# A change to a kernel

A Trainium2 kernel in raw Bass. Each change is traced through the code before it is run; then its result is given, and at the end why.

## The inputs

From the reference program:

~~~python
D_MODEL = 1024
BATCH = 1
SEQ = 256
DEPTH = 1
N_MEM = 256
EPS = 1e-6
MLSTM_HEADS = 4
MLSTM_HEAD_DIM = D_MODEL // MLSTM_HEADS
MLSTM_DIM = MLSTM_HEADS * MLSTM_HEAD_DIM
MLSTM_CHUNK = 128
CONV_WIDTH = 4
SGU_GROUPS = 8
SGU_GROUP_DIM = D_MODEL // SGU_GROUPS
SGU_DIM = SGU_GROUPS * SGU_GROUP_DIM
SGU_CHUNK = 128
N_BRANCH = 2
IN_WIDTHS = (2 * MLSTM_DIM, MLSTM_DIM, MLSTM_DIM, MLSTM_HEADS, MLSTM_HEADS, SGU_DIM, SGU_DIM, N_BRANCH * D_MODEL)
IN_DIM = sum(IN_WIDTHS)
SPLIT_POINTS = tuple(int(s) for s in np.cumsum(IN_WIDTHS)[:-1])
XATTN_HEADS = 4
XATTN_HEAD_DIM = D_MODEL // XATTN_HEADS
XATTN_DIM = XATTN_HEADS * XATTN_HEAD_DIM
MOE_GROUPS = 4
EXPERTS_PER_GROUP = 8
N_EXPERTS = MOE_GROUPS * EXPERTS_PER_GROUP
MOE_TOPK = 2
EXPERT_FF = D_MODEL // 2
MOE_BLOCK = 128
GRID_W = 64
CTX_LEN = 256
D_HYENA = 512
HYENA_ORDER = 2
FILTER_EMB = 33
FILTER_WIDTH = 64
FILTER_TARGET = 1e-2
FAST_DECAY_PCT = 0.3
SLOW_DECAY_PCT = 1.5
N_HEADS = 4
HEAD_DIM = 64
def setup_inputs(seed=0):
    out = dict(first_inputs(seed))
    for name, value in second_inputs(seed + 1).items():
        if name != "x":
            out[name + "_2"] = value
    return out
def setup_inputs(seed=0):
    import zlib
    import numpy as np
    out = dict(_drawn_inputs(seed))
    spreads = {}
    factors = {'norm_mix_g': 3.42,
     'b_gate': 8.0,
     'conv_b': 48.899,
     'mh_norm_g': 4.691,
     'sgu_norm_g': 5.064,
     'b_s': 4.104,
     'norm_x_g': 7.07,
     'norm_mem_g': 8.0,
     'b_rg': 64.0,
     'b_re': 37.744,
     'norm_f_g': 8.532,
     'b_ada_2': 3.325,
     'g_mix_post_2': 34.407,
     'g_ffn_pre_2': 2.725,
     'g_ffn_post_2': 36.074,
     'hy_conv_b_2': 28.69,
     'hy_f_b1_2': 18.183,
     'hy_f_b2_2': 19.125,
     'hy_f_b3_2': 4.639,
     'hy_f_freq_2': 25.343,
     'lambda_q1_2': 3.177,
     'lambda_k1_2': 170.824,
     'att_subln_g_2': 39.624,
     'norm_moe_g': 8.0,
     'w_rg': 3.051,
     'w_re': 3.004,
     'w1': 2.82,
     'g_mix_pre_2': 2.772,
     'hy_f_w1_2': 3.161,
     'hy_f_w2_2': 2.89,
     'hy_f_w3_2': 3.025,
     'lambda_q2_2': 8.0,
     'lambda_k2_2': 64.0}
    for name, (base, spread) in spreads.items():
        noise = np.random.default_rng([zlib.crc32(name.encode()), seed]).standard_normal(out[name].shape)
        drawn = base * np.exp(spread * noise) if base else spread * noise
        out[name] = __import__('jax').numpy.asarray(drawn.astype(out[name].dtype))
    for name, factor in factors.items():
        out[name] = (out[name] * factor).astype(out[name].dtype)
    return out
~~~

## The kernel

This version passes the check below. Parts that the changes do not touch are left out, as marked.

~~~python
from contextlib import ExitStack
import concourse.bass as bass
from concourse import mybir
ALU = mybir.AluOpType
ACT = mybir.ActivationFunctionType
AX_X = mybir.AxisListType.X
F32 = mybir.dt.float32
F32R = mybir.dt.float32r
I32 = mybir.dt.int32
P = 128
D = 1024
KD = D // P
N = 256
# ... lines 14 to 24 left out
DHY = 512
# ... lines 26 to 36 left out
SHEET1 = [("norm_mix_g", 8), ("norm_x_g", 8), ("norm_mem_g", 8), ("norm_moe_g", 8), ("conv_w", 64),
          ("conv_b", 16), ("c_2", 8), ("c_ctx_2", 8)]
# ... lines 39 to 46 left out
S1, S1_ROWS = spans(SHEET1)
S2, S2_ROWS = spans(SHEET2)
def weight_units(w):
# ... lines 50 to 55 left out
        add(name, (lambda u, k=view.shape[1], n=view.shape[2]: u[:, 0:k * n].rearrange("p (k n) -> p k n", k=k), view))
# ... lines 57 to 62 left out
    def ada_units(a, b):
        for j in range(a, b):
            whole(f"ada{j}", cols(w["w_ada_2"][0], 512 * j))
# ... lines 66 to 80 left out
    before = len(units)
# ... lines 82 to 98 left out
def two_blocks(nc, w, out):
# ... lines 100 to 106 left out
    with ExitStack() as ctx:
# ... lines 108 to 122 left out
        before = sb("before", [P, P])
# ... lines 124 to 128 left out
        cols1 = sb("cols1", [P, P])
# ... lines 130 to 151 left out
        qkT = tiles(0, 16, N)
# ... lines 153 to 193 left out
        UT = tiles(9216, NT, 3 * DHY)
# ... lines 195 to 197 left out
        Z = tiles(3072, NT, DHY)
# ... lines 199 to 217 left out
        mix_parts = split_tiles(14336, 12288)
        gate_parts = split_tiles(2048, 4096)
        mem_parts = split_tiles(14336, 8192)
        mixer2_parts = [split_tiles(10240, 0)[0], [arena_parts[:, o:o + 4 * N].rearrange("p (k n) -> p k n", k=4) for o in (9216, 3072)]]
        ff_parts = split_tiles(2048, 12288)
        featT = work[0:33, 0:N]
        fw1 = work[0:33, 256:320]
        fw2 = work[0:64, 320:384]
        hid1 = work[0:64, 384:640]
        hid65 = work[0:65, 384:640]
        hidt = arena[0:64, 13312:13568]
        def ada_parts(j):
            base = 3072 if j < 4 else 12288 if j < 7 else 9216
            return at(base + 512 * (j % 2), 512)
        bank_full = [sem(f"bank_full{b}") for b in range(8)]
        part_read = sem("part_read")
        high_ready, low_ready = sem("high_ready"), sem("low_ready")
        act_high, act_low = sem("act_high"), sem("act_low")
        bank_free = [sem(f"bank_free{b}") for b in range(8)]
        unit_loaded = [sem(f"unit_loaded{r}") for r in range(R + 1)]
        act_chain, dve_chain, pool_chain = sem("act_chain"), sem("dve_chain"), sem("pool_chain")
        s = {}
# ... lines 240 to 246 stand in the diff
        def moe_sems(tag):
            m = {n: sem(f"{tag}_{n}") for n in (
                "sel", "gate", "gathered", "gated", "upped", "turned", "down", "scattered",
                "xg", "gt", "h13", "sil", "hid", "y0", "y1", "acc")}
            m["loaded"] = [sem(f"{tag}_loaded{r}") for r in range(R + 1)]
            return m
        moe = moe_sems("moe")
        block = ctx.enter_context(nc.Block())
        def moe_slot(u):
            return (N_BEFORE + u) % R if u < R else R
        def reach(eng, which, value):
            if not (isinstance(value, int) and value == 0):
                eng.wait_ge(which, value)
        def pass_program(eng, settle, experts):
            experts(0, 0, 0, True)
            experts(0, 0, 0, False)
            with eng.Fori(1, PAIRS) as i:
                experts(i, i, 2 * i, False)
            settle(1)
            eng.wait_ge(s["count_ready"], 1)
            most = eng.value_load(count_i[0:1, 0:1], min_val=0, max_val=N)
            with eng.If(most > C):
# ... lines 269 to 272 left out
        def chained(eng, chain):
            count = {}
            def did(ins, on=None, hold=True):
                which, value = on if isinstance(on, tuple) else (chain if on is None else on, None)
                ins.then_inc(which, 1)
                if value is None:
                    value = count[id(which)] = count.get(id(which), 0) + 1
                if hold:
                    eng.wait_ge(which, value)
# ... lines 282 to 287 left out
        def full(eng, name):
            b, n = JOB[name]
            eng.wait_ge(bank_full[b], n + 1)
            return PS[b]
        def emptied(eng, *names):
            for name in names:
                b, n = JOB[name]
                eng.wait_ge(bank_free[b], n + 1)
        def jobs_of(tag, a, b=None, between="_"):
# ... lines 297 to 300 left out
        def _(pe):
# ... lines 302 to 319 left out
            def split_product(name, acts, jobs):
                i = SLOT[name]
                low = ring_parts[:, i % R, :].rearrange("p (k n) -> p k n", k=KD)
                banks = [take(job) for job, _ in jobs]
# ... lines 324 to 350 left out
            def split_tokens(tag, name, acts):
                split_product(name, acts, [(f"{tag}_{t}", [(0, 512, t, 0)]) for t in range(NT)])
            def split_features(tag, name, acts):
                split_product(name, acts, [(f"{tag}_{c}", [(j * N, N, None, (2 * c + j) * P) for j in range(2)]) for c in range(2)])
            def turn(names, src, hats=None, tiles_of=range(NT)):
                for t in tiles_of:
                    n = 2 * t
                    if hats is not None:
                        pe.wait_ge(s["norm_hat"], hats + t + 1)
                    for g in range(src.shape[2] // 512):
                        ps = take(names[n])
                        for j in range(4):
                            mm = pe.transpose(ps[:, j * P:(j + 1) * P], src[:, t, (4 * g + j) * P:(4 * g + j + 1) * P], ident[:])
                        give(names[n], mm)
                        n += 1
            def token_major(tag, lhs, wts, kn, t_list=(0, 1)):
                for t in t_list:
                    ps = take(f"{tag}_{t}")
                    for k in range(kn):
                        mm = pe.matmul(ps[:], lhs[:, k, t * P:(t + 1) * P], wts[:, k, :], start=(k == 0), stop=(k == kn - 1))
                    give(f"{tag}_{t}", mm)
            def feature_major(tag, acts, wts, kn, n_chunks):
                for c in range(0, n_chunks, 2):
                    ps = take(f"{tag}_{c // 2}")
# ... lines 375 to 378 left out
                    give(f"{tag}_{c // 2}", mm)
# ... lines 380 to 384 left out
            def ada_part(j):
                if j == 0:
                    pe.wait_ge(s["silu_c"], 2)
                    pe.wait_ge(s["pick_ready"], 1)
                wts = unit(f"ada{j}", KD, 512)
# ... lines 390 to 408 left out
            for j in range(4):
                split_features(f"qk{j}", f"in{j}", mix_parts)
                if j != 1:
                    continue
                pe.wait_ge(s["misc_in"], 48)
# ... lines 414 to 426 left out
            for i, src in enumerate((rows[0:H, 3, 0:N], rows[0:H, 3, N:2 * N])):
                for t in range(NT):
                    mm = pe.transpose(ps[:, (2 * i + t) * H:(2 * i + t + 1) * H], src[:, t * P:(t + 1) * P], ident[0:H, 0:H])
            give("ifcols", mm)
            def scores(h):
# ... lines 432 to 434 left out
                if h == 0:
                    pe.wait_ge(s["qk_ready"], 8)
                ps = take(f"s{h}")
                for c0, c1, st, t0 in ((0, 256, 0, 0), (256, 384, 1, P)):
                    for j in range(2):
                        mm = pe.matmul(ps[:, c0:c1], qkT[:, 8 + 2 * h + j, st * P:(st + 1) * P], qkT[:, 2 * h + j, t0:N],
# ... lines 441 to 545 left out
            for h in range(H):
# ... lines 547 to 551 left out
                pe.wait_ge(s["p_ready"], 2 * (h + 1))
# ... lines 553 to 729 left out
            pe.wait_ge(s["rope_done"], 4)
# ... lines 731 to 747 left out
            def gate_half(n):
                j, t, half = 2 + n // 4, n // 2 % 2, n % 2
                name = f"gg{j}_{t}"
# ... lines 751 to 802 left out
            for t in range(NT):
                accs = [take(f"dn{half}_{t}") for half in range(2)]
                for f in range(FC):
                    wts = unit(f"dn{f // 4}", min(4, FC - 4 * (f // 4)), D)
                    for half in range(2):
                        mm = pe.matmul(accs[half][:], ffT[:, f, t * P:(t + 1) * P], wts[:, f % 4, half * 512:(half + 1) * 512],
                                       start=(f == 0), stop=(f == FC - 1))
                        if f == FC - 1:
                            give(f"dn{half}_{t}", mm)
# ... lines 812 to 820 left out
        def _(dve):
            did = chained(dve, dve_chain)
            inverses, lows, act_lows = [0], [0], [0]
            def split_low(count=4):
                for _ in range(count):
                    n = lows[0]
                    lows[0] += 1
                    if n // 4 < len(SPLIT):
                        src, low, high = quarter(n)
                        dve.wait_ge(high_ready, n + 1)
                        if SPLIT[n // 4] in WHOLE_READ:
                            full(dve, WHOLE_READ[SPLIT[n // 4]])
                        dve.tensor_tensor(low, src, high, ALU.subtract).then_inc(low_ready, 1)
# ... lines 834 to 838 left out
            def inverse_rms():
                n = inverses[0]
                inverses[0] += 1
                dve.wait_ge(s["norm_rms"], n + 1)
                did(dve.reciprocal(msq[:, n, 1:2], msq[:, n, 0:1]))
                return msq[:, n, 1:2]
            def hat(dst, src, tiles_of=range(NT)):
                for t in tiles_of:
                    inv = inverse_rms()
                    did(dve.tensor_scalar(dst[:, t, :], src[:, t, :], inv, None, ALU.mult), s["norm_hat"])
            def turned_by_gain(names, dst, gain):
                for i, name in enumerate(names):
                    t, g = divmod(i, 2)
                    ps = full(dve, name)
                    did(dve.tensor_tensor(dst[:, 4 * g:4 * g + 4, t * P:(t + 1) * P], ps[:].rearrange("p (k n) -> p k n", k=4),
                                          gain[:, 4 * g:4 * g + 4].unsqueeze(2).broadcast_to([P, 4, P]), ALU.mult),
                        free(name), hold=False)
            def col1(name):
                o, n = S1[name]
                return cols1[:, o:o + n]
            def col2(name):
                o, n = S2[name]
                return cols2[:, o:o + n]
            dve.wait_ge(s["consts"], 9)
            full(dve, "sheet1")
            did(dve.tensor_copy(cols1[:], PS[JOB["sheet1"][0]][:, 0:P]), free("sheet1"))
            dve.wait_ge(s["x_in"], 16)
            hat(hat0, x)
            turned_by_gain([f"mixT{i}" for i in range(4)], actT, col1("norm_mix_g"))
            split_activations(mix_parts)
# ... lines 869 to 882 stand in the diff
                                                     in1=dst[:, sh:N], op0=ALU.mult, op1=ALU.add), free(name) if last else None)
            split_low()
            for j in range(4):
                convolve(j)
                split_low(2)
            irow, t1, t2 = rows[0:H, 3, 0:N], rows[0:H, 3, N:2 * N], rows[0:H, 3, 2 * N:3 * N]
            lrow = rows[0:H, 3, 3 * N:4 * N]
            ps = full(dve, "if")
            dve.wait_ge(s["misc_in"], 48)
            did(dve.tensor_scalar(irow, ps[0:H, 0:N], bif[:, 0:1], None, ALU.add))
            did(dve.tensor_scalar(t1, ps[0:H, N:2 * N], bif[:, 1:2], None, ALU.add), free("if"))
            did(dve.scalar_tensor_tensor(out=lrow, in0=t1, scalar=-1.0, in1=t1, op0=ALU.mult, op1=ALU.min), s["if_ready"])
            did(dve.tensor_scalar(t2, t1, 0.0, None, ALU.min))
            split_low(2)
            dve.wait_ge(s["decay_cols"], 1)
            did(dve.tensor_tensor(t2, t2, lrow, ALU.subtract))
            did(dve.tensor_tensor_scan(t1, ones[0:H, 0:1].broadcast_to([H, N]), t2, 0.0, ALU.mult, ALU.add))
            did(dve.tensor_tensor(irow, irow, t1, ALU.subtract), s["gate_rows"])
            did(dve.tensor_tensor_scan(lrow, irow, irow, 0.0, ALU.max, ALU.max))
            did(dve.tensor_scalar(t2, lrow, -1.0, None, ALU.mult), s["gate_rows"])
            did(dve.tensor_tensor(t1, t1, lrow, ALU.add), s["gate_rows"])
            for j in range(4, 8):
                convolve(j)
                if j < 7:
                    split_low(2)
            split_low()
# ... lines 909 to 912 left out
            def mask(h):
                ps = full(dve, f"mrow{h}")
                did(dve.tensor_tensor(E[:, 0:P], ps[:, 0:P], late[:], ALU.add), hold=False)
                did(dve.tensor_copy(E[:, P:2 * P], ps[:, P:2 * P]), hold=False)
# ... lines 917 to 927 left out
                    if h == 0 and t == 0:
                        dve.wait_ge(s["decay_cols"], 2)
                    den = stat[:, 56:57]
                    did(dve.tensor_copy(den, ps[:, DH:DH + 1]))
                    did(dve.scalar_tensor_tensor(out=den, in0=den, scalar=-1.0, in1=den, op0=ALU.mult, op1=ALU.max))
                    did(dve.tensor_scalar(den, den, stat[:, 24 + t * H + h:25 + t * H + h], None, ALU.max))
                    did(dve.reciprocal(stat[:, 57:58], den))
                    did(dve.tensor_scalar(hq[:, h, t, :], ps[:, 0:DH], stat[:, 57:58], None, ALU.mult), free(name))
            for h in range(H):
                mask(h)
                if h:
                    head(h - 1)
                split_low()
            head(H - 1)
            split_low()
            split_activations(gate_parts)
            split_low()
            dve.wait_ge(s["h_rms"], 1)
            dve.wait_ge(s["rows1_in"], 32)
            did(dve.reciprocal(stat[:, 40:48], stat[:, 32:40]))
            emptied(dve, *jobs_of("o", 2, 2))
            for h in range(H):
                for t in range(NT):
# ... lines 951 to 961 stand in the diff
                    split_low()
                for t in range(NT):
                    ps = full(dve, f"g{j}_{t}")
                    did(dve.tensor_tensor(G[:, t, j * 512:(j + 1) * 512], ps[:], rows[:, 2 + j // 2, (j % 2) * 512:(j % 2 + 1) * 512], ALU.add),
                        free(f"g{j}_{t}"))
            for i in range(2):
                ps = full(dve, f"ws{i}")
                did(dve.tensor_tensor(wsT[:, 4 * i:4 * i + 4, :], ps[:].rearrange("p (g n) -> p g n", g=4),
                                      upto[:].unsqueeze(1).broadcast_to([P, 4, P]), ALU.mult), free(f"ws{i}"))
            emptied(dve, *jobs_of("u", 2, 2))
            bs = col2("b_s")
            for t in range(NT):
                for i in range(2):
                    ps = full(dve, f"mx{t}{i}")
                    for j in range(4):
                        g = 4 * i + j
                        did(dve.scalar_tensor_tensor(out=U[:, t, g * P:(g + 1) * P], in0=ps[:, j * P:(j + 1) * P], scalar=bs[:, g:g + 1],
                                                     in1=U[:, t, g * P:(g + 1) * P], op0=ALU.add, op1=ALU.mult),
                            free(f"mx{t}{i}") if j == 3 else None, hold=(j == 3))
            dve.wait_ge(s["G_ready"], 8)
            did(dve.tensor_tensor(U[:], U[:], G[:, :, D:2 * D], ALU.mult), hold=False)
            did(dve.tensor_tensor(OG[:], OG[:], G[:, :, 0:D], ALU.mult))
            did(dve.tensor_tensor(COMB, OG[:], U[:], ALU.add), s["comb_ready"])
            def ada(j):
                name = f"adaB{j}"
                ps = full(dve, name)
                if j in (4, 5, 10, 11):
                    row = rows[:, 1 if j < 6 else 2, (j % 2) * 512:(j % 2 + 1) * 512]
                    did(dve.tensor_tensor(row, ps[:], row, ALU.add), free(name))
                else:
                    b0, o = 4 * j, 4 * j if j < 4 else 16 + 4 * (j - 6)
                    did(dve.tensor_tensor(adaT[:, o:o + 4, :], ps[:, 0:8].rearrange("p (c n) -> p c n", n=2),
                                          col2("b_ada_2")[:, b0:b0 + 4].unsqueeze(2).broadcast_to([P, 4, 2]), ALU.add), free(name))
# ... lines 995 to 997 left out
            def turned_modulated(names, dst, i, o, who):
                for n, name in enumerate(names):
                    t, g = divmod(n, 2)
                    ps = full(dve, name)
                    for j in range(4):
                        k = 4 * g + j
                        did(dve.tensor_scalar(dst[:, k, t * P:(t + 1) * P], ps[:, j * P:(j + 1) * P], gsc[:, i, k:k + 1],
                                              adaT[:, o + k, who:who + 1], ALU.mult, ALU.add),
                            free(name) if j == 3 else None, hold=False)
            hat(memhat, memhat)
            for j in range(3):
                ada(j)
            turned_by_gain([f"memT{i}" for i in range(4)], actT, col1("norm_mem_g"))
            split_activations(mem_parts)
            split_low()
            ada(3)
            modulated_gain(0, "g_mix_pre_2", 0, 0)
            modulated_gain(1, "g_mix_pre_2", 0, 1)
            split_low()
            for i in range(4):
                if i % 2 == 0:
                    split_low()
                nm = f"xk{i // 2}_{i % 2}"
# ... lines 1021 to 1026 left out
            def residual(tag, dst):
                for t in range(NT):
                    for j in range(2):
                        ps = full(dve, f"{tag}{j}_{t}")
                        did(dve.tensor_tensor(x[:, t, j * 512:(j + 1) * 512], x[:, t, j * 512:(j + 1) * 512], ps[:], ALU.add), free(f"{tag}{j}_{t}"))
                    hat(dst, x, (t,))
# ... lines 1033 to 1048 left out
            turned_by_gain([f"xT{i}" for i in range(4)], actT, col1("norm_x_g"))
# ... lines 1050 to 1054 left out
            for j in range(4, 7):
                ada(j)
# ... lines 1057 to 1066 left out
            for h in range(H):
# ... lines 1068 to 1072 left out
                for t in range(NT):
                    did(dve.tensor_scalar(pX[:, t, :], pX[:, t, :], stat[:, 14 + t:15 + t], None, ALU.mult), s["p_ready"], hold=(t == 1))
                ps = full(dve, f"xpT{h}")
                did(dve.tensor_copy(pXT[:], ps[:].rearrange("p (m n) -> p m n", m=2)), free(f"xpT{h}"))
                ada(7 + h)
                ps = full(dve, f"xo{h}")
                did(dve.tensor_copy(oT2[:, 2 * h:2 * h + 2, :], ps[:].rearrange("p (e n) -> p e n", e=2)), free(f"xo{h}"))
            ada(11)
# ... lines 1081 to 1087 left out
            turned_by_gain([f"moeT{i}" for i in range(4)], actT, col1("norm_moe_g"))
# ... lines 1089 to 1116 left out
            def first_max(dst, src, mx, tmp, n):
                did(dve.tensor_reduce(mx, src, AX_X, ALU.max))
                did(dve.tensor_tensor(tmp, src, mx.unsqueeze(2).broadcast_to([P, NT, n]), ALU.is_equal))
# ... lines 1120 to 1122 left out
                did(dve.tensor_tensor(dst, tmp, m2.unsqueeze(2).broadcast_to([P, NT, n]), ALU.is_equal))
# ... lines 1124 to 1126 left out
            dve.wait_ge(s["order_ready"], 1)
# ... lines 1128 to 1149 left out
            did(dve.memset(RK[:, :, PASSES * NE:COLS], -1.0), hold=False)
            did(dve.memset(GATE[:, :, PASSES * NE:COLS], 0.0), hold=False)
            for p in range(1, PASSES):
                did(dve.tensor_copy(GATE[:, :, p * NE:(p + 1) * NE], GATE[:, :, 0:NE]), hold=False)
            did(dve.scalar_tensor_tensor(out=RK[:, :, 0:NE], in0=ps[:, 0:64].rearrange("p (t e) -> p t e", t=NT), scalar=1.0, in1=CH,
                                         op0=ALU.add, op1=ALU.mult))
            for p in range(PASSES - 1, -1, -1):
                did(dve.tensor_scalar(RK[:, :, p * NE:(p + 1) * NE], RK[:, :, 0:NE], -1.0 - p * C, None, ALU.add),
                    s["rank_ready"] if p == 0 else None, hold=False)
            did(dve.tensor_reduce(cnt, ps[:, 64:96], AX_X, ALU.max), free("rank"))
            did(dve.tensor_copy(count_i[:], cnt[0:1, :]), s["count_ready"])
            def experts(pair, step, col, first):
                g8 = col1("norm_moe_g").unsqueeze(2).broadcast_to([P, KD, C])
# ... lines 1163 to 1195 left out
                            n = 4 * j + 2 * t + half
                            reach(dve, moe["scattered"], 8 * step + n + 1)
                            reach(dve, moe["acc"], 8 * step + max(n - 3, 0))
                            xs = x[:, t, half * 512:(half + 1) * 512]
                            dve.tensor_tensor(xs, xs, PS[6 + half][:], ALU.add).then_inc(moe["acc"], 1)
                select(3, 0, col + 2)
                xg(2, 1)
                select(4, 1, col + 3)
                hid(0)
                y1(0)
                hid(1)
                acc(0)
                y1(1)
                xg(3, 0)
                acc(1)
            def settle(passes):
                dve.wait_ge(moe["gt"], NE * passes + 1)
                dve.wait_ge(moe["gated"], NE * passes + 1)
                dve.wait_ge(moe["acc"], 4 * NE * passes)
            pass_program(dve, settle, experts)
            dve.sem_inc(s["main_done"], 1)
            for t in range(NT):
                inv = inverse_rms()
# ... lines 1219 to 1227 stand in the diff
                    b = work[:, 0:512].rearrange("p (c d) -> p c d", d=64)
                    a4 = v[:, t, :].rearrange("p (c r h d) -> p (c r) h d", r=2, h=2, d=16)
                    b4 = work[:, 0:512].rearrange("p (c r h d) -> p (c r) h d", r=2, h=2, d=16)
                    for hf in range(2):
                        for r in range(2):
                            sn = rope[:, 1, t, r * 32 + hf * 16:r * 32 + hf * 16 + 16].unsqueeze(1).broadcast_to([P, 8, 16])
                            did(dve.tensor_tensor(b4[:, r::2, hf, :], a4[:, r::2, 1 - hf, :], sn, ALU.mult), hold=(hf == 1 and r == 1))
                    did(dve.tensor_tensor(a, a, rope[:, 0, t, :].unsqueeze(1).broadcast_to([P, 8, 64]), ALU.mult))
                    did(dve.tensor_tensor(a, a, b, ALU.add), s["rope_done"])
            emptied(dve, "p4_0", "p4_1")
            dve.wait_ge(s["rope_in"], 32)
            for t in range(NT):
                rotate(Kall, (t,))
                split_low(2)
            hw = col2("hy_conv_w_2").rearrange("p (w c) -> p w c", w=3)
            hb = col2("hy_conv_b_2")
            for j in range(6):
                if j % 2 == 0:
                    split_low()
                name = f"hy{j // 2}_{j % 2}"
                ps = full(dve, name)
                for i in range(2):
                    c = 2 * j + i
                    src, dst = ps[:, i * N:(i + 1) * N], uT[:, c, :]
                    did(dve.tensor_scalar(dst, src, hw[:, 1, c:c + 1], hb[:, c:c + 1], ALU.mult, ALU.add))
                    did(dve.scalar_tensor_tensor(out=dst[:, 1:N], in0=src[:, 0:N - 1], scalar=hw[:, 0, c:c + 1], in1=dst[:, 1:N],
                                                 op0=ALU.mult, op1=ALU.add))
                    did(dve.scalar_tensor_tensor(out=dst[:, 0:N - 1], in0=src[:, 1:N], scalar=hw[:, 2, c:c + 1], in1=dst[:, 0:N - 1],
# ... lines 1256 to 1260 left out
            for o in range(2):
                hr, hi = spectra[:, :, o, 0, :], spectra[:, :, o, 1, :]
                for f in range(2):
                    ur = full(dve, f"U{o}0{f}")
                    did(dve.tensor_tensor(Yre[:, f, :], ur[:], hr[:, f, :], ALU.mult), hold=False)
                    did(dve.tensor_tensor(Yim[:, f, :], ur[:], hi[:, f, :], ALU.mult), free(f"U{o}0{f}"), hold=False)
# ... lines 1267 to 1274 left out
                for t in range(NT):
                    emptied(dve, f"utok{t}{o + 1}")
                    ps = full(dve, f"conv{o}{t}")
                    src = (Z if o else UT)[:, t, 0:DHY]
                    did(dve.tensor_tensor(Ytmp[:, t, :], src, rows[:, 3, o * 512:(o + 1) * 512], ALU.mult))
# ... lines 1280 to 1305 left out
            did(dve.tensor_scalar(Oc, O, 2.0 ** 80, -2.0 ** 80, ALU.min, ALU.max), s["O_clamped"])
            dve.wait_ge(s["O_rms"], 1)
            did(dve.tensor_scalar(stat[:, 40:48], stat[:, 32:40], 2.0 ** 128 * OSCALE ** 2, OSCALE, ALU.is_lt, ALU.mult))
            did(dve.tensor_scalar(stat[:, 32:40], stat[:, 32:40], 1.0 / DV, EPS * OSCALE ** 2, ALU.mult, ALU.add), s["O_ms"])
# ... lines 1310 to 1318 left out
                did(dve.tensor_copy(oT4[:, :, t * P:(t + 1) * P], ps[:].rearrange("p (k n) -> p k n", k=4)), free(f"oT{t}"))
            emptied(dve, *jobs_of("gg", 2, 2))
            for t in range(NT):
                for half in range(2):
                    nm = f"hyo{half}_{t}"
                    ps = full(dve, nm)
                    g = G2[:, t, half * 512:(half + 1) * 512]
                    did(dve.tensor_tensor(g, g, ps[:], ALU.mult), free(nm))
            for t in range(NT):
                dve.wait_ge(s["G2_ready"], t + 1)
                for half in range(2):
                    nm = f"atto{half}_{t}"
                    ps = full(dve, nm)
                    g = G2[:, t, D + half * 512:D + (half + 1) * 512]
                    c = comb2[:, t, half * 512:(half + 1) * 512]
                    did(dve.tensor_tensor(g, g, ps[:], ALU.mult), free(nm))
                    did(dve.tensor_tensor(c, g, G2[:, t, half * 512:(half + 1) * 512], ALU.add), s["comb2_ready"])
            def post(tag, t, row):
                for half in range(2):
                    name = f"{tag}{half}_{t}"
                    ps = full(dve, name)
                    did(dve.tensor_copy(mixed[:, t, half * 512:(half + 1) * 512], ps[:]), free(name))
                inv = inverse_rms()
# ... lines 1342 to 1354 stand in the diff
            hat(hat1, x, (1,))
            turned_modulated([f"fT{i}" for i in range(4)], actT, 2, 16, 0)
            split_activations(ff_parts)
            dve.wait_ge(s["rowsh_in"], 32)
            did(dve.tensor_tensor(rows[:, 2, :], rows[:, 2, :], rows[:, 3, :], ALU.mult))
            for j in range(FC // 2):
                split_low()
                emptied(dve, f"gate{j}")
                ps = full(dve, f"up{j}")
                did(dve.tensor_tensor(ffT[:, 2 * j:2 * j + 2, :], ffs[:, j % 2, :].rearrange("p (c n) -> p c n", c=2),
                                      ps[:].rearrange("p (c n) -> p c n", c=2), ALU.mult), free(f"up{j}"))
            for t in range(NT):
                post("dn", t, 2)
        @block.scalar
        def _(act):
            did = chained(act, act_chain)
            norms, highs = [0], [0]
            def split_high(count=4):
                for _ in range(count):
                    n = highs[0]
                    highs[0] += 1
                    if n // 4 < len(SPLIT):
                        src, low, high = quarter(n)
                        if n % 4 == 0:
                            i = SLOT[SPLIT[n // 4]]
                            act.wait_ge(unit_loaded[i % R], 16 * PARTS_UP_TO[i])
                        if n >= 4:
                            act.wait_ge(*PART_END[n - 4])
                        act.activation(high, src, ACT.Copy).then_inc(high_ready, 1)
            def split_activations(names, parts):
                for i, name in enumerate(names):
                    emptied(act, name)
                    act.activation(eighth(i, parts[0]), eighth(i, actT), ACT.Copy).then_inc(act_high, 1)
            def rms(src, dst, tiles_of=range(NT)):
                for t in tiles_of:
                    n = norms[0]
                    norms[0] += 1
                    did(act.activation(dst[:, t, :], src[:, t, :], ACT.Square, accum_out=msq[:, n, 0:1]))
                    did(act.activation(msq[:, n, 0:1], msq[:, n, 0:1], ACT.Sqrt, scale=1.0 / src.shape[2], bias=eps[:, 0:1]), s["norm_rms"])
            act.wait_ge(s["consts"], 9)
            act.wait_ge(s["x_in"], 16)
            rms(x, hat0)
            split_activations([f"mixT{i}" for i in range(4)], mix_parts)
            split_high()
            emptied(act, "sheet1")
            for i, nm in enumerate(("c_2", "c_ctx_2")):
# ... lines 1401 to 1415 stand in the diff
                for t in range(NT):
                    nm = f"v{j}_{t}"
                    ps = full(act, nm)
                    did(act.activation(V[:, t, j * 512:(j + 1) * 512], ps[:], ACT.Copy), free(nm))
            emptied(act, "ifcols")
            did(act.activation(stat[:, 24:32], stat[:, 16:24], ACT.Exp, scale=-1.0), s["decay_cols"])
            def decay_weights(h):
                emptied(act, f"mrow{h}")
                did(act.activation(E[:, 0:256], E[:, 0:256], ACT.Exp, bias=stat[:, 8 + h:9 + h]), s["E_ready"], hold=False)
                did(act.activation(E[:, 256:384], E[:, 256:384], ACT.Exp, bias=stat[:, 12 + h:13 + h]), s["E_ready"], hold=False)
            def gated(j, kind, dst, func):
                for t in range(NT):
                    nm = f"{kind}{j}_{t}"
                    ps = full(act, nm)
                    did(act.activation(dst[:, t, j * 512:(j + 1) * 512], ps[:], func), free(nm))
            decay_weights(0)
            split_high()
            gated(0, "o", OG, ACT.Sigmoid)
            decay_weights(1)
            split_high()
            gated(1, "o", OG, ACT.Sigmoid)
            decay_weights(2)
            split_high()
            gated(0, "u", U, ACT.Gelu_apprx_tanh)
            decay_weights(3)
            split_high()
            gated(1, "u", U, ACT.Gelu_apprx_tanh)
            split_high()
            full(act, f"s{H - 1}")
            split_activations([f"mixT{i}" for i in range(4)], gate_parts)
            gated(0, "sv", SV, ACT.Gelu_apprx_tanh)
            split_high()
            gated(1, "sv", SV, ACT.Gelu_apprx_tanh)
            emptied(act, *[f"num{h}{t}" for h in range(H) for t in range(NT)])
            for h in range(H):
# ... lines 1451 to 1458 stand in the diff
                for t in range(NT):
                    emptied(act, f"g{j}_{t}")
                    g = G[:, t, j * 512:(j + 1) * 512]
                    did(act.activation(g, g, ACT.Sigmoid), s["G_ready"], hold=False)
            def ada(j):
                if j not in (0, 1, 4, 5, 7, 8):
# ... lines 1465 to 1475 stand in the diff
                for t in range(NT):
                    nm = f"xv{j}_{t}"
                    ps = full(act, nm)
                    did(act.activation(V2[:, t, j * 512:(j + 1) * 512], ps[:], ACT.Copy), free(nm))
            act.wait_ge(s["filt_arg"], 1)
            did(act.activation(hid1, hid1, ACT.Sin), s["filt_sin"])
            act.wait_ge(s["filt_arg"], 2)
            did(act.activation(hid1, hid1, ACT.Sin), s["filt_sin"])
            for t in range(NT):
                emptied(act, f"out0_{t}", f"out1_{t}")
                rms(x, hat2, (t,))
            act.wait_ge(s["lam_dot"], 2)
            did(act.activation(stat[:, 60:62], stat[:, 58:60], ACT.Exp), s["lam_exp"])
            for j in range(4, 7):
                ada(j)
            for i in range(4):
                nm = f"xq{i // 2}_{i % 2}"
                ps = full(act, nm)
                did(act.activation(qT2[:, 2 * i:2 * i + 2, :], ps[:].rearrange("p (k n) -> p k n", k=2), ACT.Copy), free(nm))
            emptied(act, *jobs_of("f3_", 2, 4, ""))
            for h in range(H):
                act.wait_ge(s["xmax"], h + 1)
# ... lines 1498 to 1500 left out
                for t in range(NT):
                    did(act.activation(pX[:, t, :], ps[:, t * N:(t + 1) * N], ACT.Exp, scale=DH ** -0.5, bias=stat[:, 10 + t:11 + t],
                                       accum_out=stat[:, 12 + t:13 + t]), s["xexp"])
                act.sem_inc(free(f"xs{h}")[0], 1)
                if h == 0:
                    ada(7)
                ada(8 + h)
# ... lines 1508 to 1512 left out
            def spectrum(o):
                full(act, f"spec{o}11")
                for part in range(2):
                    for f in range(2):
                        nm = f"spec{o}{part}{f}"
                        ps = full(act, nm)
                        did(act.activation(spectra[:, f, o, part, :], ps[:], ACT.Copy), free(nm), hold=False)
# ... lines 1520 to 1527 left out
            def experts(pair, step, col, first):
# ... lines 1529 to 1541 left out
                def sil(j):
                    reach(act, moe["turned"], 2 * step + j + 1)
                    reach(act, moe["hid"], 2 * step + j)
                    act.activation(silT[:, j], PS[3][:].rearrange("p (k a c) -> p k a c", k=KF, a=2)[:, :, 0, :], ACT.Silu)\
# ... lines 1546 to 1568 left out
            split_high()
            for source, at_tile in (("c", NT), ("", 0)):
                if source == "":
                    split_activations([f"hT{i}" for i in range(4)], mixer2_parts)
                for nm, dst in (("p4", Kall), ("p5", Vall)):
                    if source == "":
                        split_high()
                    for t in range(NT):
                        name = f"{nm}{source}_{t}"
                        ps = full(act, name)
                        did(act.activation(dst[:, at_tile + t, :], ps[:], ACT.Copy), free(name), hold=False)
            split_high(12)
            for t in range(NT):
                ps = full(act, f"p3_{t}")
                did(act.activation(Q[:, t, :], ps[:], ACT.Copy), free(f"p3_{t}"), hold=False)
            for t in range(NT):
                for i in (1, 2):
                    ps = full(act, f"utok{t}{i}")
                    did(act.activation(UT[:, t, i * 512:(i + 1) * 512], ps[:], ACT.Copy), free(f"utok{t}{i}"), hold=False)
            for j in range(2):
                for t in range(NT):
                    act.wait_ge(s["Y_ready"], 4)
                    nm = f"gg{j}_{t}"
                    ps = full(act, nm)
                    did(act.activation(G2[:, t, j * 512:(j + 1) * 512], ps[:], ACT.Sigmoid), free(nm), hold=False)
            act.wait_ge(s["Y_ready"], 8)
            for n in range(H * NT):
# ... lines 1596 to 1598 left out
                for i, dst in enumerate((pA, pB)):
# ... lines 1600 to 1602 left out
                    did(act.activation(dst, ps[:], ACT.Exp, scale=0.125, bias=stat[:, 24 + i:25 + i], accum_out=stat[:, 26 + i:27 + i]), s["dexp"])
                    act.sem_inc(free(nm)[0], 1)
                if n % 2:
                    j, tile = 2 + n // 4, n // 2 % 2
                    ps = full(act, f"gg{j}_{tile}")
                    did(act.activation(G2[:, tile, j * 512:(j + 1) * 512], ps[:], ACT.Copy), free(f"gg{j}_{tile}"), hold=False)
            act.wait_ge(s["O_clamped"], 1)
            for n in range(H * NT):
                h, t = divmod(n, NT)
                o = Oc[:, t, h * DV:(h + 1) * DV]
                did(act.activation(o, o, ACT.Square, scale=OSCALE, accum_out=stat[:, 32 + n:33 + n]), s["O_rms"] if n == 7 else None)
            act.wait_ge(s["O_ms"], 1)
            did(act.activation(stat[:, 32:40], stat[:, 32:40], ACT.Sqrt), s["O_rms"])
            for t in range(NT):
                emptied(act, f"gg2_{t}", f"gg3_{t}")
                did(act.activation(G2[:, t, D:2 * D], G2[:, t, D:2 * D], ACT.Sigmoid), s["G2_ready"], hold=False)
            split_high()
# ... lines 1620 to 1625 left out
            for j in range(FC // 2):
                split_high()
# ... lines 1628 to 1630 left out
                did(act.activation(ffs[:, j % 2, :], ps[:], ACT.Silu), free(f"gate{j}"))
# ... lines 1632 to 1635 left out
        def _(pool):
# ... lines 1637 to 1654 left out
            pool.dma_start(wif[:], w["w_in"][0][:, 4096:4096 + 2 * H].rearrange("(k p) n -> p k n", p=P)).then_inc(s["misc_in"], 16)
            for g in range(2):
                pool.dma_start(bif[:, g:g + 1], w["b_if"][0, g * H:(g + 1) * H].rearrange("(h a) -> h a", a=1)).then_inc(s["misc_in"], 16)
# ... lines 1658 to 1660 left out
            for name, n in SHEET2:
                o = S2[name][0]
                src = w[name]
                if name == "b_ada_2":
                    src = src[0].rearrange("(r p) -> r p", p=P)
                elif name == "b_s":
                    src = src[0]
                elif name == "hy_conv_w_2":
                    src = src[0].rearrange("w (r p) -> (w r) p", p=P)
                else:
                    src = src[0].rearrange("(r p) -> r p", p=P)
                pool.dma_start(sheet[o:o + n, :], src).then_inc(s["sheet2_in"], 16)
# ... lines 1673 to 1700 left out
            for i in range(2):
                pool.dma_start(rope[:, i], w["rope"][i].rearrange("(t p) d -> p t d", p=P)).then_inc(s["rope_in"], 16)
# ... lines 1703 to 1711 left out
            did(pool.iota(rt[:, 704:736], [[1, NE]], base=0, channel_multiplier=0, allow_small_or_imprecise_dtypes=True), s["order_ready"])
# ... lines 1713 to 1715 left out
        def _(sp):
            sp.dma_start(x[:], w["x"][0].rearrange("(t p) n -> p t n", p=P)).then_inc(s["x_in"], 16)
            for name, n in SHEET1:
                o = S1[name][0]
                src = w[name] if name == "c_ctx_2" else w[name][0]
                if name == "conv_w":
                    src = src.rearrange("w (r p) -> (w r) p", p=P)
                else:
                    src = src.rearrange("(r p) -> r p", p=P)
                sp.dma_start(sheet[o:o + n, :], src).then_inc(s["sheet1_in"], 16)
# ... lines 1726 to 1734 left out
            def pair_loads(pair, before_unit):
                for j in range(2):
                    for q, nm in enumerate(("w1", "w3", "w2")):
                        u = 3 * j + q
                        before_unit(u)
                        src = w[nm][0, bass.ds(2 * pair + j, 1)].rearrange("a (k p) n -> p (a k) n", p=P)
                        sp.dma_start(ring[:, moe_slot(u), :].rearrange("p (k n) -> p k n", n=src.shape[2]), src)\
# ... lines 1742 to 1760 left out
            for t in range(NT):
                sp.wait_ge(s["x_new"], 5 + t)
                sp.dma_start(out[0, t * P:(t + 1) * P, :], x[:, t, :]).then_inc(s["out_stored"], 16)
            sp.wait_ge(s["out_stored"], 16 * NT)
_IN = ["x", "mem", "norm_mix_g", "w_in", "b_gate", "b_if", "conv_w", "conv_b", "mh_norm_g", "sgu_norm_g", "w_s", "b_s", "w_out",
# ... lines 1766 to 1804 left out
~~~

## The check

Each version is built for the chip and then run in the instruction-level simulator with its race detector on. The run must end, and the outputs must be finite and agree with the reference within bounds. A version can fail by a data race, a semaphore race, a deadlock, NaN or inf, wrong values, a read of memory that it has not written, or a refusal by the build. The simulator fills memory that was never written with NaN and refuses most reads of bytes that still belong to an earlier tile.

## Change 1, to the kernel above

~~~diff
--- before.py
+++ after.py
@@ -240,7 +240,7 @@
         for name in ("E_ready G_ready O_rms On_ready SVn_ready Y_ready Z_ready a_ready choice_ready "
                      "comb2_ready comb_ready consts count_ready ctx_in decay_cols dexp dmax down filt_arg "
                      "filt_in hid_ones fw3_in filt_sin gate_rows hF_ready h_rms if_ready lam_dot lam_exp lam_in main_done mem_in "
-                     "misc_in norm_hat norm_rms out_stored p_ready qk_ready rank_ready order_ready pick_ready G2_ready O_ms O_clamped rope_done rope_in "
+                     "misc_in norm_hat norm_rms out_stored p_ready qk_ready rank_ready order_ready pick_ready conv_begun G2_ready O_ms O_clamped rope_done rope_in "
                      "route_exp route_in rows1_in rows2_in rows_g rowsh_in rowsp_in sheet1_in sheet2_in silu_c "
                      "upped wroute_in x_in x_new xexp xmax ").split():
             s[name] = sem(name)
@@ -869,14 +869,13 @@
             split_low()
             did(dve.tensor_reduce(pick[:], ident[:].rearrange("p (g r) -> p r g", g=4)[:, 0:2, :], AX_X, ALU.add), s["pick_ready"])
             cw = col1("conv_w").rearrange("p (w c) -> p w c", w=4)
-            cb = col1("conv_b")
             def convolve(j):
                 name = f"qk{j // 2}_{j % 2}"
                 ps = full(dve, name)
                 for i in range(2):
                     c = 2 * j + i
                     src, dst = ps[:, i * N:(i + 1) * N], qkT[:, c, :]
-                    did(dve.tensor_scalar(dst, src, cw[:, 3, c:c + 1], cb[:, c:c + 1], ALU.mult, ALU.add))
+                    dve.wait_ge(s["conv_begun"], 2 * (j + 1))
                     for sh in (1, 2, 3):
                         last = i == 1 and sh == 3
                         did(dve.scalar_tensor_tensor(out=dst[:, sh:N], in0=src[:, 0:N - sh], scalar=cw[:, 3 - sh, c:c + 1],
@@ -951,11 +950,12 @@
                     did(dve.scalar_tensor_tensor(out=hq[:, h, t, :], in0=hq[:, h, t, :], scalar=stat[:, 40 + h * NT + t:41 + h * NT + t],
                                                  in1=rows[:, 0, h * DH:(h + 1) * DH], op0=ALU.mult, op1=ALU.mult))
                     did(dve.tensor_tensor(OG[:, t, h * DH:(h + 1) * DH], OG[:, t, h * DH:(h + 1) * DH], hq[:, h, t, :], ALU.mult))
+                if h % 2:
+                    split_low(2)
             for t in range(NT):
                 inv = inverse_rms()
                 did(dve.scalar_tensor_tensor(out=SV[:, t, :], in0=SV[:, t, :], scalar=inv, in1=rows[:, 1, :],
                                              op0=ALU.mult, op1=ALU.mult), s["SVn_ready"], hold=False)
-            split_low()
             dve.wait_ge(s["rowsp_in"], 32)
             for j in range(4):
                 if j in (0, 1):
@@ -1219,9 +1219,10 @@
                 did(dve.scalar_tensor_tensor(out=x[:, t, :], in0=x[:, t, :], scalar=inv, in1=rows[:, 0, :],
                                              op0=ALU.mult, op1=ALU.mult), s["x_new"])
             hat(hatH, x)
+            split_low()
             turned_modulated([f"hT{i}" for i in range(4)], actT, 0, 0, 0)
             split_activations(mixer2_parts)
-            split_low(8)
+            split_low()
             def rotate(v, tiles_of=range(NT)):
                 for t in tiles_of:
                     a = v[:, t, :].rearrange("p (c d) -> p c d", d=64)
@@ -1342,13 +1343,14 @@
                 did(dve.scalar_tensor_tensor(out=mixed[:, t, :], in0=mixed[:, t, :], scalar=inv, in1=rows[:, row, :],
                                              op0=ALU.mult, op1=ALU.mult))
                 did(dve.tensor_tensor(x[:, t, :], x[:, t, :], mixed[:, t, :], ALU.add), s["x_new"])
-            split_low()
             for t in range(NT):
                 for i in (2 * t, 2 * t + 1):
                     g = i % 2
                     ps = full(dve, f"c2T{i}")
                     did(dve.tensor_copy(comb2T[:, 4 * g:4 * g + 4, t * P:(t + 1) * P], ps[:].rearrange("p (k n) -> p k n", k=4)), free(f"c2T{i}"))
-                if t:
+                if t == 0:
+                    split_low()
+                else:
                     post("mo", 0, 1)
                     hat(hat1, x, (0,))
             post("mo", 1, 1)
@@ -1401,15 +1403,26 @@
                 o, k = S1[nm]
                 did(act.activation(scT[:, :, i], cols1[:, o:o + k], ACT.Silu), s["silu_c"])
             lrow = rows[0:H, 3, 3 * N:4 * N]
-            split_high()
+            cw = cols1[:, S1["conv_w"][0]:S1["conv_w"][0] + 64].rearrange("p (w c) -> p w c", w=4)
+            cb = cols1[:, S1["conv_b"][0]:S1["conv_b"][0] + 16]
+            def silu(j):
+                emptied(act, f"qk{j // 2}_{j % 2}")
+                did(act.activation(qkT[:, 2 * j:2 * j + 2, :], qkT[:, 2 * j:2 * j + 2, :], ACT.Silu), s["qk_ready"], hold=False)
+            split_high(6)
             for j in range(8):
-                split_high(2)
+                if j < 7:
+                    split_high(2)
                 if j == 4:
                     act.wait_ge(s["if_ready"], 1)
                     did(act.activation(lrow, lrow, ACT.Exp))
                     did(act.activation(lrow, lrow, ACT.Ln, bias=ones[0:H, 0:1]), s["decay_cols"])
-                emptied(act, f"qk{j // 2}_{j % 2}")
-                did(act.activation(qkT[:, 2 * j:2 * j + 2, :], qkT[:, 2 * j:2 * j + 2, :], ACT.Silu), s["qk_ready"], hold=False)
+                ps = full(act, f"qk{j // 2}_{j % 2}")
+                for c in (2 * j, 2 * j + 1):
+                    act.activation(qkT[:, c, :], ps[:, (c % 2) * N:(c % 2 + 1) * N], ACT.Identity, scale=cw[:, 3, c:c + 1],
+                                   bias=cb[:, c:c + 1]).then_inc(s["conv_begun"], 1)
+                if j:
+                    silu(j - 1)
+            silu(7)
             for j in range(2):
                 if j:
                     split_high()
@@ -1451,8 +1464,9 @@
                 for t in range(NT):
                     did(act.activation(G[:, 0, 0:DH], hq[:, h, t, :], ACT.Square, accum_out=stat[:, 32 + h * NT + t:33 + h * NT + t]))
             did(act.activation(stat[:, 32:40], stat[:, 32:40], ACT.Sqrt, scale=1.0 / DH, bias=eps[:, 0:1]), s["h_rms"])
+            split_high(2)
             rms(SV, tiles(12288, NT, D))
-            split_high()
+            split_high(2)
             for j in range(4):
                 if j in (0, 1):
                     split_high()
@@ -1465,11 +1479,13 @@
                     full(act, f"adaB{j - 2}")
                 ps = full(act, f"adaA{j}")
                 did(act.activation(ada_parts(j), ps[:], ACT.Copy), free(f"adaA{j}"), hold=False)
+            ada(0)
+            ada(1)
             act.wait_ge(s["mem_in"], 16)
             rms(memhat, tiles(0, NT, D))
+            ada(2)
+            ada(3)
             split_high()
-            for j in range(4):
-                ada(j)
             split_activations([f"memT{i}" for i in range(4)], mem_parts)
             split_high(12)
             for j in range(2):
~~~

### Trace

1. Hunks in order.
 - Semaphore list: adds `conv_begun`.
 - DVE `convolve`: drops the first-tap `tensor_scalar` and `cb`, waits `conv_begun >= 2*(j+1)`.
 - DVE head norm: `split_low(2)` after h=1 and h=3 replaces the `split_low()` after the SV loop.
 - DVE hatH: `split_low(8)` becomes four before the hT turn and four after it.
 - DVE c2T: `split_low()` moves behind the t=0 copies.
 - ACT qk loop: Identity writes the first tap from PSUM into `qkT`; silu lags by one; quarters go 6, then 2 for j<7.
 - ACT SV: `split_high(2)` on each side of `rms(SV)`.
 - ACT ada: `ada(0)`, `ada(1)` before `mem_in`; the split comes after `ada(3)`.

2. Names and operands. `conv_begun` is created by the same `.split()` loop. In ACT, `cw[:, 3, c:c+1]` and `cb[:, c:c+1]` are [P,1] slices of `cols1` in SBUF; S1 gives conv_w 64 rows and conv_b 16. ScalarE takes per-partition scale and bias pointers, computes func(scale*in+bias) and reads PSUM. `cols1` is written by the DVE copy that frees "sheet1", and ACT has already run `emptied(act, "sheet1")`. The operands are legal and written.

3. Data of one convolve. At j=0 ACT waits for `full` of qk0_0, writes chunks 0 and 1, and increments to 2 at completion. DVE waits for 2 before either chunk, so its taps read finished `dst`. j=3 waits 8, j=7 waits 16; 16 increments exist. Only ACT increments, in FIFO order, so value 2(j+1) means exactly the chunks through 2j+1. No semaphore race.

4. Can ACT and DVE meet in one PSUM bank? DVE touches bank j only after both ACT reads of it completed. While DVE is on j, ACT is on j+1's job, held simultaneously from its own `take`, so in another bank. The PE reuses the bank after `free(name)` by DVE's last tap, which follows ACT's reads through `conv_begun`. Ordered.

5. Silu. `silu(j-1)` begins with `emptied`, the completion of DVE's i=1, sh=3 tap, whose predecessors are all held. It is called for 0..6 in the loop and 7 after, giving 8 `qk_ready` increments, what the PE waits for.

6. Could ACT's earlier first write into `qkT` hit older users of arena 0..4095? ACT writes only after qk0_0 is full; the in-order PE has by then finished the hat0 transposes, whose sources DVE had completed. DVE's possibly concurrent work is lows in the ring and `pick`. Nothing printed overlaps.

7. Deadlock question, since DVE convolve now depends on ACT. Highs: 0..3 early, then 4..9, then 10,11 at j=0. High 11 needs PART_END[7], the end of unit 1, hence lows through 7. DVE does 0..3 and 4..7 before convolve(0). Good.
 - j=1: highs 12,13 need lows 8,9, issued after convolve(0), which needs only value 2.
 - j=3: highs 16,17 need lows 12,13, after convolve(2).
 - j=4: highs 18,19 need lows 14,15, after convolve(3), value 8 given at j=3. Then ACT waits `if_ready`; DVE reaches it after low 15 with no further ACT need, then runs lows 16,17 (highs present) and waits `decay_cols`, which ACT supplies before its j=4 taps.
 - j=5: highs 20,21 need lows 16,17, done. j=6: highs 22,23 need lows 18,19, after convolve(4).
 - j=7: no split. Total 6+14=20, as 4+16 before.

8. Bank supply in that chain: unit 1 must complete before any qk0 bank is freed. The bank table is left out. The earlier code let DVE free qk0 without ACT; here the qk1 pair must not share the qk0 pair's banks. Eight banks exist and these are four jobs; for later units, convolves up to two behind have been freed. Unit 4 at j=5 could follow "ifcols", but `gate_rows` is produced before convolve(4), so that also moves. No printed line shows a cycle.

9. Head norm. Counting gives highs and lows at 52 here. DVE after h=1 waits for highs 52,53, issued by ACT right after `h_rms` is signalled; they need PART_END[48],[49], whose lows are already done. After h=3, highs 54,55 follow `rms(SV)`, which takes only ACT work. `inverse_rms` comes after. Total still 4. The PE's order around unit 12 is left out; its banks would be `num`, `o`, `u`, `sv` ones, and DVE evacuates g before ws and mx, so a dependence on SVn_ready is not indicated.

10. Does the earlier `split_high(2)` get overwritten by `rms(SV)` scratch at 12288..14335? `quarter` is left out, but the wait on PART_END[n-4] shows a rolling four-quarter buffer in use by unit 12 during that same rms, so it cannot lie in that scratch.

11. hatH. The first four lows need ACT's `split_high()`, issued before the "c" evacuations, and possibly `full` of a WHOLE_READ job. ACT drains p4c and p5c before it waits for hT; that those jobs do not need hT freed is likely, but rests on the PE's order and the banks (unseen). The sum is 8 as before.

12. c2T. DVE's lows now come later. ACT's highs do not wait on them within the unit, and the t=0 `mo` product is a plain consumer of comb2T. `post("mo", 0, 1)` still comes at t=1. No wait disappears.

13. ada and mem. `ada(0)`, `ada(1)` need full adaA0, adaA1. DVE runs `hat(memhat)` first, which needs ACT's rms, now behind those two. Would the PE turn memT before adaA0? DVE evacuates adaB0..2 before memT, and old ACT finished ada(3) before splitting memT activations; the PE adaA jobs 0 and 1 thus need no memhat. `ada(2)` waits adaB0 full, a PE read of ada_parts(0), still inside `ada`. Writes go to 3072..4095; `rms` scratch is 0..2047: disjoint.

14. High 64 onward now follows ada(3). DVE's `split_low()` waits for it ahead of DVE `ada(3)`. The xk product already needed ACT's memT activations, which stood after ada(3), so adaA3 precedes xk0. No cycle. One loose end: `mem_in` no longer precedes the first ada writes; whether its DMA gate also ordered some reader of 3072..4095 is in left-out lines. The PE's g units, which read gate_parts there, precede adaA0 by the DVE and ACT order.

15. Weighing. The riskiest new access is DVE reading `dst` written by ACT in another queue; `dve.wait_ge(s["conv_begun"], 2 * (j + 1))` closes it, and `emptied` closes silu. Quarter totals and order stay consistent. Left are unseen bank sharing (deadlock) and the lost `mem_in` ordering (race). A pass is expected.

Verdict before the run: it passes the check (chance of passing: 82 in 100).

### Result

The version passed the check.

## Why change 1 passed

A near version failed with a data race:

~~~text
PsumBankConflict: PSUM bank conflict (core 0): DVE READ(bank5) and the earlier Activation READ(bank5) both use PSUM bank 5, partitions 0-31, and nothing orders them: the earlier instruction is Activation instruction #24 and engine DVE is only synchronized with Activation instructions through #23.
Prior Instruction I-7447 : ACT Activation out=[dt.float32@arena_set+256:[[16384, 128], [1, 256]]] in=[dt.float32@bank5_set+256:[[512, 128], [1, 256]], dt.float32@cols1_set+97:[[128, 128], [1, 1]], dt.float32@cols1_set+81:[[128, 128], [1, 1]], 0] func=ActivationFunctionType.Identity  update:S[conv_begun]++1
[cut]
~~~

From that version to this one:

~~~diff
--- before.py
+++ after.py
@@ -876,5 +876,5 @@
                     c = 2 * j + i
                     src, dst = ps[:, i * N:(i + 1) * N], qkT[:, c, :]
-                    dve.wait_ge(s["conv_begun"], c + 1)
+                    dve.wait_ge(s["conv_begun"], 2 * (j + 1))
                     for sh in (1, 2, 3):
                         last = i == 1 and sh == 3
@@ -1344,5 +1344,4 @@
                                              op0=ALU.mult, op1=ALU.mult))
                 did(dve.tensor_tensor(x[:, t, :], x[:, t, :], mixed[:, t, :], ALU.add), s["x_new"])
-            split_low()
             for t in range(NT):
                 for i in (2 * t, 2 * t + 1):
@@ -1350,5 +1349,7 @@
                     ps = full(dve, f"c2T{i}")
                     did(dve.tensor_copy(comb2T[:, 4 * g:4 * g + 4, t * P:(t + 1) * P], ps[:].rearrange("p (k n) -> p k n", k=4)), free(f"c2T{i}"))
-                if t:
+                if t == 0:
+                    split_low()
+                else:
                     post("mo", 0, 1)
                     hat(hat1, x, (0,))
~~~

The tightest place is the first trip, j=0. Both chunks of `qk0_0` lie in one PSUM bank: ACT reads each with `ACT.Identity`, and DVE reads the same bank for the shifted taps. `dve.wait_ge(s["conv_begun"], 2 * (j + 1))` sits inside the chunk loop, so even chunk 0 waits until both ACT reads have completed. ACT alone increments `conv_begun`, twice per job.

The near version waited for `c + 1`. At c=0 that value is 1, which covers the data in `dst` but not ACT's second read. The message shows exactly this. The earlier instruction is I-7447, ACT's Identity from `bank5_set+256`, its operands `cols1_set+81` and `cols1_set+97` being the c=1 tap and bias, while DVE is synchronized only through #23, one short of #24. DVE's chunk 0 read is therefore the likely partner; its line is cut.

The deciding rule is given by the message and by the Trainium skill's PSUM page: two engines may not touch one bank and 32-partition quadrant together, two reads at disjoint columns included. The bank returns to the PE only after DVE's last tap, through `free(name)`, and `silu(j - 1)` follows through `emptied`. The near version also differs in where a `split_low()` stands near the `c2T` copies; the message does not touch that.

The trace in hindsight. The forecast was right. Steps 3 and 4 decided it: waiting for 2 before either chunk orders both the data and the shared bank, the second being what the near version lost. Recounted, 16 `conv_begun` increments, 20 quarters as before, 52 at the head norm and 64 before the mem split all hold. Steps 8 and 9 rested on the left-out bank table and PE order, step 6 on unseen arena users, step 10 on inferring where `quarter` points, step 11 on unseen banks and PE order, step 13 on an inferred PE job order, and step 14 on the extent of `gate_parts`. The pass settles, for the simulator, the doubts about bank sharing and the lost `mem_in` ordering; it settles nothing about the chip.

To carry over. When part of a PSUM evacuation moves to a second engine, check that the other engine waits for all of the first engine's reads of that bank, not only for the chunk whose data it needs.
